# A change to a kernel

A Trainium2 kernel in raw Bass. Each change is traced through the code before it is run; then its result is given, and at the end why.

## The inputs

From the reference program:

~~~python
D_MODEL = 1024
BATCH = 1
SEQ = 256
DEPTH = 2
N_MEM = 256
D_FF = 2816
EPS = 1e-6
GLA_HEADS = 4
GLA_DK = D_MODEL // 2 // GLA_HEADS
GLA_DV = D_MODEL // GLA_HEADS
GLA_GATE_RANK = 16
GLA_GATE_TAU = 16.0
GLA_CHUNK = 64
MLA_HEADS = 8
MLA_Q_RANK = 384
MLA_KV_RANK = 256
MLA_NOPE = 128
MLA_ROPE = 64
MLA_DV = 128
ROPE_BASE = 10000.0
Q_BLOCK = 128
MEM_HEADS = 4
MEM_DH = 128
MEM_Q_WIDTH = MEM_HEADS * MEM_DH
MIX_WIDTH = D_MODEL + MEM_Q_WIDTH
GLA_WIDTHS = (GLA_HEADS * GLA_DK, GLA_HEADS * GLA_DK, GLA_HEADS * GLA_DV,
              GLA_GATE_RANK, GLA_HEADS * GLA_DV, MEM_Q_WIDTH)
GLA_IN = sum(GLA_WIDTHS)
GLA_SPLITS = tuple(int(c) for c in np.cumsum(GLA_WIDTHS)[:-1])
MLA_WIDTHS = (MLA_Q_RANK, MLA_KV_RANK, MLA_ROPE, MEM_Q_WIDTH)
MLA_IN = sum(MLA_WIDTHS)
MLA_SPLITS = tuple(int(c) for c in np.cumsum(MLA_WIDTHS)[:-1])
N_GLA = (DEPTH + 1) // 2
N_MLA = DEPTH // 2
DEPTH_2 = 1
D_MIX = D_MODEL
D_LRU = D_MIX // 2
LRU_HEADS = 8
CONV_WIDTH = 4
LRU_C = 8.0
def setup_inputs(seed=0):
    out = dict(first_inputs(seed))
    for name, value in second_inputs(seed + 1).items():
        if name != "x":
            out[name + "_2"] = value
    return out
def setup_inputs(seed=0):
    import zlib
    import numpy as np
    out = dict(_drawn_inputs(seed))
    spreads = {}
    factors = {'ffn1_norm': 3.083,
     'ffn2_norm': 3.936,
     'mem_norm': 7.709,
     'memq_norm': 8.0,
     'memk_norm': 8.0,
     'gla_out_norm': 4.093,
     'mla_q_norm': 8.0,
     'mla_kv_norm': 8.0,
     'mla_qn_norm': 8.0,
     'mla_qr_norm': 8.0,
     'mla_kn_norm': 8.0,
     'mla_kr_norm': 8.0,
     'norm1_g_2': 4.01,
     'conv_b_2': 3.542,
     'lru_ba_f_2': 29.041,
     'lru_bx_f_2': 27.014,
     'lru_ba_b_2': 33.028,
     'lru_bx_b_2': 21.443,
     'norm2_g_2': 4.974,
     'normf_g_2': 22.856}
    for name, (base, spread) in spreads.items():
        noise = np.random.default_rng([zlib.crc32(name.encode()), seed]).standard_normal(out[name].shape)
        drawn = base * np.exp(spread * noise) if base else spread * noise
        out[name] = __import__('jax').numpy.asarray(drawn.astype(out[name].dtype))
    for name, factor in factors.items():
        out[name] = (out[name] * factor).astype(out[name].dtype)
    return out
~~~

## The kernel

This version passes the check below. Parts that the changes do not touch are left out, as marked.

~~~python
from contextlib import ExitStack
import concourse.bass as bass
from concourse import mybir
import numpy as np
ALU = mybir.AluOpType
ACT = mybir.ActivationFunctionType
AX = mybir.AxisListType
F32 = mybir.dt.float32
F32R = mybir.dt.float32r
BF16 = mybir.dt.bfloat16
I32 = mybir.dt.int32
P = 128
D = 1024
KD = D // P
T = 256
TT = T // P
# ... lines 17 to 19 left out
CW = 256
NCH = FF // CW
N_EVEN, N_ODD = (NCH + 1) // 2, NCH // 2
NFFN = 4
# ... lines 24 to 28 left out
MEMW = EH * EDH
CAT = (D + MEMW) // P
DL = 512
CT = DL // P
CONV = 4
LRU_C = 8.0
# ... lines 35 to 46 stand in the diff
    for name, n in names:
        VROW[name] = at
        at += n
    return at
NVA = _pack([("ffn1", 16), ("ffn2", 16), ("mix", 16), ("mem", 16), ("norm1", 8), ("norm2", 8), ("gla_b", 4),
# ... lines 52 to 58 stand in the diff
    c = np.zeros((P, NCONST), np.float32)
    i = np.arange(P)
    c[:, C_ID:C_ID + P] = np.eye(P)
    c[:, C_ONES:C_ONES + P] = 1.0
    c[:, C_BLK:C_BLK + P] = (i[:, None] // ROPE) == (i[None, :] // ROPE)
# ... lines 64 to 94 left out
def program(nc, A, out):
    ctx = ExitStack()
    with ctx:
        def sem(name):
            return ctx.enter_context(nc.semaphore(name))
# ... lines 100 to 104 left out
        keep, keep_at = place("keep", 52736 - 10 * SLOT - ARENA)
# ... lines 106 to 114 left out
        xT = words(KD * T).rearrange("p (k t) -> p k t", k=KD)
        xn = words(TT * D).rearrange("p (t d) -> p t d", t=TT)
# ... lines 117 to 120 left out
        memhat = words(KD * T).rearrange("p (k t) -> p k t", k=KD)
        memT = words(KD * T).rearrange("p (k t) -> p k t", k=KD)
        cst = words(NCONST)
        ident, ones = cst[:, C_ID:C_ID + P], cst[:, C_ONES:C_ONES + P]
# ... lines 125 to 130 stand in the diff
        small = words(256)
        rrow = words(T)
        x = xnT.rearrange("p k t -> p (k t)").rearrange("p (t d) -> p t d", t=TT)
        sq = xn.rearrange("p t d -> p (t d)")
        xs = sq.rearrange("p (k t) -> p k t", k=KD)
        up_sb = sq[:, 2 * T:4 * T].rearrange("p (j t) -> p j t", j=2)
        rcol = small[:, 28:30]
# ... lines 138 to 153 left out
        ps = ctx.enter_context(nc.psum_tensor("ps", [P, 8, HALF], F32))
        def bank(b):
            return ps[:, b, :]
        ybank = ps[:, 4:8, :].rearrange("p (t h) n -> p t h n", t=TT)
        def yT(k):
            return ps[:, 4 + k // 2, (k % 2) * T:(k % 2 + 1) * T]
# ... lines 160 to 203 left out
        x_ready = sem("x_ready")
# ... lines 205 to 209 left out
        wout_used = sem("wout_used")
        tile_done = sem("tile_done")
        act_out = sem("act_out")
        dve_out = sem("dve_out")
# ... lines 214 to 218 left out
        y_bank = sem("y_bank")
        nsq_done = sem("nsq_done")
# ... lines 221 to 223 left out
        r_done = sem("r_done")
# ... lines 225 to 271 left out
        four_low = sem("four_low")
        odd_zero = sem("odd_zero")
        four_fold = sem("four_fold")
        lru_full = sem("lru_full")
# ... lines 276 to 282 stand in the diff
        r_exp = sem("r_exp")
        r_aff = sem("r_aff")
        onehot_ready = sem("onehot_ready")
        gx_done = sem("gx_done")
        gx_half = sem("gx_half")
        xe_half = sem("xe_half")
        moe_ready = [sem(f"moe_ready{i}") for i in range(WIDES)]
        moe_used = sem("moe_used")
        xe_ready = sem("xe_ready")
# ... lines 292 to 308 left out
        def plan(name, bnk, eng):
            count[eng] += 1
            where[name] = (len(order), bnk, eng, count[eng])
            order.append(name)
        def done(name):
            return where[name][0] + 1
        def out_of(name):
            _, _, eng, n = where[name]
            return (act_out if eng == "act" else dve_out), n
        def tbank(name):
            return bank(where[name][1])
# ... lines 320 to 428 left out
            plan(f"lg{i}", 4 + i, "dve")
        for i in range(CT):
            plan(f"fa{i}", i, "dve")
        for i in range(CT):
            plan(f"fb{i}", i, "act")
# ... lines 434 to 443 stand in the diff
        prev, seen = {}, {}
        for name in order:
            b = where[name][1]
            prev[name] = seen.get(b)
# ... lines 448 to 464 left out
        def mix_slot_free(eng, n):
# ... lines 466 to 468 left out
            if what.startswith("wout"):
                i = (*WOUT, WOUT2)[int(what[-1])].index(i)
                eng.wait_ge(wout_used, (0, CAT // 2, CAT)[("wout0", "wout1", "wout2").index(what)] + i + 1)
# ... lines 472 to 487 left out
            eng.wait_ge(tile_done, done(task))
# ... lines 489 to 538 left out
        def flat(ap):
            return ap.rearrange("p a b -> p (a b)")
# ... lines 541 to 544 left out
        PAR = (0, 0, 1, 1)
# ... lines 546 to 588 left out
        ehid, ehT = [flat(xT)[:, i * HALF:(i + 1) * HALF] for i in (2, 3)]
        esilu = ehid
        eout = flat(xT)[:, 0:2 * HALF].rearrange("p (h n) -> p h n", h=2)
        E0 = 8 * SLOT
        aff = v3(E0, TT, NE)
        slot_rows = v3(E0 + 32, TT, NE + 1)
        S1 = v3(E0 + 72, TT, CAP)
        sge = v3(E0 + 136, TT, P)
        pe_T = v3(E0 + 392, TT, P)
        work = rrow
# ... lines 599 to 605 stand in the diff
        sel, mean_part = cst[:, C_SEL:C_SEL + NE + 1], cst[:, C_PART:C_PART + CAP]
        gain2 = small[:, 240:240 + KD]
        mhalf = small[:, 248:248 + TT]
        mem_rows = slot(8).rearrange("p (t d) -> p t d", t=TT)
# ... lines 610 to 616 left out
        def filled(f, c, b):
            before = sum(N_EVEN if PAR[g] == b else N_ODD for g in range(f))
            return before, c - (b ^ PAR[f])
        def gu_landed(eng, f, c, b):
            before, k = filled(f, c, b)
            eng.wait_ge(gu_ready[b], 32 * (before + 1) - 16 * (b == 0) + k * 16)
        def dn_landed(eng, f, c, b):
            before, k = filled(f, c, b)
            eng.wait_ge(dn_ready[b], 16 * (before + 1) + k * 8)
        @block.sync
        def _(sp):
            def w8(w, c0, n):
                return w.rearrange("(k p) n -> p k n", p=P)[:, :, c0:c0 + n]
            def gu_loads(f, c, b):
# ... lines 631 to 633 left out
                if f % 2 and isinstance(c, int) and c == 1:
                    sp.wait_ge(wout_used, (3, CAT // 2 + 3)[f // 2])
# ... lines 636 to 639 left out
            def dn_load(f, c, b):
                wd = A[f"ffn{f % 2 + 1}_w_down"][f // 2]
                after(sp, dn_used, f, c)
                if f % 2 and isinstance(c, int) and c == 1:
                    sp.wait_ge(wout_used, (CAT // 2, CAT)[f // 2])
# ... lines 645 to 649 left out
            def ffn_loads(f):
                p = PAR[f]
                if f == 0:
                    gu_loads(0, 0, p)
                    sp.dma_start(cst[:, P:NCONST], A["const"][:, P:NCONST]).then_inc(const_loaded, 16)
# ... lines 655 to 743 left out
            for i in range(12):
# ... lines 745 to 760 left out
                if i in (5, 7, 8, 9):
                    sp.wait_ge(wout_used, CAT + (1, None, 2, 3, 4)[i - 5])
# ... lines 763 to 781 left out
            for t in range(TT):
                for h, ready in ((1, out_done), (0, out_act)):
                    sp.wait_ge(ready, t + 1)
                    sp.dma_start(out[0][t * P:(t + 1) * P, h * HALF:(h + 1) * HALF],
                                 xn[:, t, h * HALF:(h + 1) * HALF]).then_inc(stored, 16)
# ... lines 787 to 800 left out
        pieces = []
# ... lines 802 to 837 left out
        E_1 = ("e1", EH, False, D // P, 160, EH)
        M_1 = ("m", MH, True, 0, 96, 2 * EH)
        def stat(at, h, i):
            return small[:, at + 8 * h + i:at + 8 * h + i + 2]
        def lru_bufs(dr):
            i_ = (mixT, memhat)[dr]
            return (memT, memhat)[dr][:, 0:CT, :], i_[:, CT:KD, :], (mixH, mixT)[dr][:, 0:CT, :], xs[:, CT * dr:CT * (dr + 1), :]
        @block.tensor
        def _(pe):
            def begin(name):
                if prev[name] is not None:
                    pe.wait_ge(*out_of(prev[name]))
            def end(ins):
                ins.then_inc(tile_done, 1)
            def fed(n, b):
                pe.wait_ge(xnT_dve, 4 * n + b + 1)
            def mean_square(n, to):
                pe.wait_ge(sum_done, n + 1)
                return pe.matmul(to[:, 0:T], mean, sq[:, 0:T], start=True, stop=True)
            def zero_y():
                for b in range(4, 8):
                    pe.matmul(bank(b), zero_bf[0:1, 0:P], zero_bf[0:1, :], start=True, stop=False,
                              skip_group_check=True)
            def ffn(f):
# ... lines 862 to 867 left out
                def gate_up_first(b):
                    if f:
                        pe.wait_ge(gu_split, NCH * f * 2 + 2)
                    for k in range(KD if f else 0):
                        if k % 2 == 0:
                            fed(n, k // 2)
                        for j in range(2):
                            for i in range(2):
                                y = ps[:, 2 * b + j, i * T:(i + 1) * T]
                                for m, (w_, x_) in enumerate(terms(b, i, j, k)):
                                    ins = pe.matmul(y, w_, x_, start=(k == i == m == 0), stop=(k == KD - 1 and m == 2),
                                                    skip_group_check=True)
                    for m, i in () if f else ((0, 0), (1, 0), (0, 1), (1, 1), (2, 0), (2, 1)):
# ... lines 881 to 886 left out
                        for k in range(KD):
# ... lines 888 to 893 left out
                            for j in range(2):
                                w_, x_ = terms(b, i, j, k)[m]
# ... lines 896 to 898 left out
                    if f:
                        mean_square(n, bank(4)).then_inc(rsum_done, 1)
# ... lines 901 to 994 left out
            def piece(name):
                _, sq, _, vals, m, _ = pieces[piece_no[name]]
# ... lines 997 to 1006 left out
            def head_turn(kind, h):
                tag, n, causal_, _, _, before = kind
                begin(f"{tag}.tr{h}")
                pe.wait_ge(pn_done, before + h + 1)
# ... lines 1011 to 1017 left out
            def head_values(kind, values, h):
                tag, n, causal_, _, _, before = kind
                begin(f"{tag}.pv{h}")
                pe.wait_ge(*out_of(f"{tag}.tr{h}"))
                for mt in range(TT):
                    q0 = P if causal_ and mt else 0
                    ins = pe.matmul(tbank(f"{tag}.pv{h}")[:, q0:T], values[:, mt, h * P:(h + 1) * P],
                                    pT[:, h % 2, mt * T + q0:(mt + 1) * T], start=(mt == 0), stop=(mt == 1),
                                    skip_group_check=True)
# ... lines 1027 to 1050 left out
            def project_split(L, first, last):
                for n in range(first, last):
                    s = WOUT[L][n]
                    pe.wait_ge(cat_split, L * CAT // 2 + n + 1)
                    w = weights((f"wout{L}", s), 2)
                    for d in range(KD):
                        for j in range(2):
                            k = 2 * s + j
                            wh, wl = [part[:, j, d * P:(d + 1) * P] for part in w]
                            c_h, c_l = [hi(c)[:, k, :] for c in (catT_hi, catT)]
                            for m, (c_, w_) in enumerate(((c_h, wh), (c_l, wh), (c_h, wl))):
                                ins = pe.matmul(yT(d), w_, c_, start=(n == 0 and d % 2 == j == m == 0),
                                                stop=(n == CAT // 2 - 1 and j == 1 and m == 2), skip_group_check=True)
                        if n == CAT // 2 - 1 and d in (1, 3, 5):
# ... lines 1065 to 1082 stand in the diff
            for _ in range(4):
                pe.matmul(bank(0)[:, 0:P], ident, ident, start=True, stop=True)
            for t in range(TT):
                pe.wait_ge(x_loaded[t], 16)
                for k in range(KD):
                    ins = pe.transpose(yT(k)[:, t * P:(t + 1) * P], xn[:, t, k * P:(k + 1) * P], ident)
# ... lines 1089 to 1304 left out
            for i in range(CT):
                begin(f"fa{i}")
                even_, odd_ = tbank(f"fa{i}")[:, 0:P], tbank(f"fa{i}")[:, P:2 * P]
                pe.matmul(even_, four[:, i, 0:P], fc[:, 0:P], start=True, stop=True, skip_group_check=True)
                pe.matmul(odd_, fodd[:, i, :], fc[:, P:2 * P], start=False, stop=False, skip_group_check=True)
                end(pe.matmul(odd_[0:1, :], four[:, i, P:P + 1], fc[:, 0:P], start=False, stop=True, skip_group_check=True))
            for i in range(CT):
                begin(f"fb{i}")
                pe.wait_ge(*out_of(f"fa{i}"))
                for m in range(2):
                    ins = pe.matmul(tbank(f"fb{i}")[:, 0:T], fab[:, i, m * P:(m + 1) * P], fc[:, 2 * P + m * T:2 * P + (m + 1) * T],
                                    start=(m == 0), stop=(m == 1))
                end(ins)
# ... lines 1318 to 1332 stand in the diff
                return ins
            def rows_back(t, h):
                begin(f"xr{2 * t + h}")
                for k in range(4):
# ... lines 1337 to 1354 stand in the diff
                ins = pe.matmul(tbank("ls")[:, t * (NE + 1):(t + 1) * (NE + 1)], parts[:, t * P:(t + 1) * P], sel,
# ... lines 1356 to 1362 stand in the diff
                ins = pe.transpose(tbank("s0")[:, t * P:(t + 1) * P], aff[:, t, 0:1].broadcast_to([P, P]), ident)
            end(ins)
            begin("aft")
# ... lines 1366 to 1376 stand in the diff
                for t in range(TT):
                    ins = pe.transpose(tbank("slt")[:, t * NE:(t + 1) * NE], work[0:NE, t * P:(t + 1) * P],
                                       ident[0:NE, 0:NE])
                end(ins)
            def counted():
                begin("cum")
                pe.wait_ge(tri_ready, 1)
                pe.wait_ge(*out_of("slt"))
                for i, (t, m, of) in enumerate(((0, tri, 0), (1, ones, 0), (1, tri, 1))):
                    ins = pe.matmul(tbank("cum")[:, t * NE:(t + 1) * NE], m, mask[:, of, :], start=(i == 0), stop=(i != 1),
# ... lines 1387 to 1392 stand in the diff
                        b = bank(2) if first and k >= 2 else bank(1)
# ... lines 1394 to 1400 stand in the diff
            def combine(e, h, tiles=range(TT)):
                pe.wait_ge((eo_act, eo_dve)[h], e + 1)
                for t in tiles:
                    ins = pe.matmul(ybank[:, t, h, :], pe_T[:, t, :], eout[:, h, :], start=False, stop=False,
                                    skip_group_check=True)
                    ins.then_inc(y_done if h == 0 or t == 0 else cmb_done, 1)
            def expert(e, n0, q, first=False, third=False):
                def landed_wide(i):
                    n = n0 + i
                    pe.wait_ge(moe_ready[wide_of(n)], 16 * load_turn(n) + (36 // RING * 16 * q if q is not None else 0))
                    return wide(wide_of(n))
                if first:
                    gather(e)
                if q is not None:
                    pe.wait_ge(xe_ready, e + 1)
                for i in range(8):
                    half = i // 4
                    if i == 0 and q is None:
# ... lines 1419 to 1425 stand in the diff
                    if i == 4 and q is not None:
                        pe.wait_ge(peT_ready, e)
                    w = landed_wide(i).rearrange("p (k n) -> p k n", k=2)
                    for kk in range(2):
                        k = 2 * (i % 4) + kk
                        for j in range(NJ):
# ... lines 1432 to 1439 stand in the diff
                                       ehid.rearrange("p (q b) -> p b q", b=4)[:, b, :], ident)
                ins.then_inc(tr_done, 1)
                pe.wait_ge(sge_ready, e + 1)
                for t in range(TT):
                    ins = pe.transpose(bank(1)[:, t * P:(t + 1) * P], sge[:, t, :], ident)
                ins.then_inc(tr_done, 1)
                if q is not None:
# ... lines 1447 to 1454 left out
                for i in range(8, 12):
# ... lines 1456 to 1469 left out
                    if third and i < 11:
                        for _ in range(2 if i == 8 else 1):
                            pe.matmul(bank(0), ident, xn[:, 0, 0:HALF], start=True, stop=True)
                if not third:
# ... lines 1474 to 1480 stand in the diff
                    expert(3 * q + 1 + r, 12 + 12 * r, q, first=(r == 0), third=(r == 2))
        @block.scalar
        def _(act):
# ... lines 1484 to 1488 left out
            def feed(n, late=True):
                gname, g0 = GAINS[n]
                for b in range(4):
                    act.wait_ge(x_ready, 4 * n + b + 1)
                    if late:
                        for k in (2 * b, 2 * b + 1):
                            ins = act.activation(hi(xnT)[:, k, :], xT[:, k, :], ACT.Copy, scale=vcol(gname, g0 + k))
                        ins.then_inc(xnT_act, 1)
                    squares(b)
            def squares(b):
                act.activation(sq[:, b * 2 * T:(b + 1) * 2 * T], flat(xT[:, 2 * b:2 * b + 2, :]),
                               ACT.Square).then_inc(nsq_done, 1)
            def root(of):
                act.activation(rrow, of, ACT.Sqrt, bias=epsc).then_inc(r_root, 1)
# ... lines 1503 to 1534 left out
            def ffn(f):
# ... lines 1536 to 1539 left out
                if f == 0:
# ... lines 1541 to 1543 left out
                    for t in range(TT):
                        act.activation(memT[:, 4 * t:4 * t + 4, :], mem_rows[:, t, :], ACT.Square,
                                       accum_out=small[:, 18 + t:19 + t]).then_inc(mem_ssq, 1)
                act.wait_ge(rsum_done, f + 1)
                root(bank(4)[:, 0:T])
                if f == 0:
                    act.wait_ge(mem_ssq, 2)
                    act.activation(small[:, 18:20], small[:, 18:20], ACT.Sqrt, bias=epsc, scale=1.0 / D).then_inc(mem_ssq, 1)
# ... lines 1552 to 1595 left out
            def piece_squares(name):
                i = piece_no[name]
                _, sq, _, vals, _, _ = pieces[i]
# ... lines 1599 to 1604 left out
            def piece_log(name):
                i = piece_no[name]
                _, _, rs, vals, _, inv = pieces[i]
# ... lines 1608 to 1611 left out
            def piece_root(name):
                _, _, rs, vals, _, _ = pieces[piece_no[name]]
# ... lines 1614 to 1626 left out
            def head_exp(kind, i):
                tag, n, causal_, _, at, before = kind
# ... lines 1629 to 1634 left out
            def head_copy(kind, h):
                tag, n, causal_, _, at, before = kind
# ... lines 1637 to 1725 left out
            def gla_squares():
                for t in range(TT):
                    for h in range(GH):
# ... lines 1729 to 1731 left out
                        act.activation(gt1[:, h, :], o_rows[:, t, h * GDV:(h + 1) * GDV], ACT.Square,
                                       accum_out=small[:, 32 + 4 * t + h:33 + 4 * t + h]).then_inc(go_ssq, 1)
# ... lines 1734 to 1829 left out
            act.wait_ge(wout_used, CAT // 2 + 1)
# ... lines 1831 to 1837 left out
            act.dma_start(gain2, A["norm2_g_2"].rearrange("(p k) -> p k", k=KD)).then_inc(gain2_loaded, 16)
# ... lines 1839 to 1850 left out
            for dr in range(2):
# ... lines 1852 to 1856 left out
                act.activation(flat(b_), flat(a_), ACT.Square).then_inc(l_sq, 1)
# ... lines 1858 to 1866 left out
            act.activation(small[:, 46:47], epsc, ACT.Gelu_apprx_tanh)
# ... lines 1868 to 1870 left out
                act.activation(gel[:, i, :], gel[:, i, :], ACT.Gelu_apprx_tanh).then_inc(gel_done, 1)
            for h in range(2):
                split_mix(("wout2", WOUT2[2 + h]))
# ... lines 1874 to 1887 stand in the diff
            def expert(e, first):
                act.wait_ge(moe_used, 12 * e + 4)
                act.activation(esilu, bank(0), ACT.Silu).then_inc(es_done, 1)
                act.wait_ge(tr_done, 2 * e + 1)
                act.activation(ehT, bank(0), ACT.Copy).then_inc(hT_ready, 1)
                act.wait_ge(dn_half, e + 1)
                if not first:
                    act.wait_ge(cmb_done, e)
                act.activation(eout[:, 0, :], bank(2), ACT.Copy).then_inc(eo_act, 1)
# ... lines 1897 to 1900 left out
            for n, (h, t) in enumerate((h, t) for h in range(2) for t in range(TT)):
                act.wait_ge(*((cmb_done, NE) if h and t else (y_done, 3 * NE - 2 + n)))
                act.activation(xn[:, t, h * HALF:(h + 1) * HALF], ybank[:, t, h, :], ACT.Square,
                               accum_out=small[:, 16 + 2 * h + t:17 + 2 * h + t]).then_inc(ssq_done, 1)
                if h:
# ... lines 1906 to 1908 left out
                    act.activation(ssq, ssq, ACT.Sqrt, bias=small[:, 16 + t:17 + t], scale=1.0 / D).then_inc(root_done, 1)
            for t in range(TT):
                act.wait_ge(z_done, t + 1)
                act.wait_ge(r_done, NFFN + 3 + t)
                act.activation(xn[:, t, 0:HALF], xn[:, t, 0:HALF], ACT.Copy, scale=small[:, 18 + t:19 + t]).then_inc(out_act, 1)
        @block.vector
        def _(dve):
# ... lines 1916 to 1927 left out
            def take(n, b, factor):
                xs_, y_ = xT[:, 2 * b:2 * b + 2, :], ps[:, 4 + b, :].rearrange("p (k t) -> p k t", k=2)
                if n == 0:
                    dve.wait_ge(x_turned, b + 1)
                    dve.tensor_copy(xs_, y_).then_inc(x_ready, 1)
                else:
                    dve.wait_ge(*y_waits(n)[b])
                    dve.scalar_tensor_tensor(out=xs_, in0=y_, scalar=factor, in1=xs_, op0=ALU.mult,
                                             op1=ALU.add).then_inc(x_ready, 1)
            def feed(n, factor):
                for b in range(4):
                    take(n, b, factor)
                    if b:
                        low(n, b - 1, xT)
                low(n, 3, xT)
# ... lines 1943 to 1945 left out
            def normed(n):
                inverse(n).then_inc(dve_out, 1)
                dve.wait_ge(*out_of(f"R{n}"))
                for b in range(4):
                    dve.tensor_tensor(xs[:, 2 * b:2 * b + 2, :], xT[:, 2 * b:2 * b + 2, :],
                                      rrow.unsqueeze(1).broadcast_to([P, 2, T]), ALU.mult).then_inc(xs_done, 1)
                for b in range(4):
                    low(n, b, xs)
            def split_gu(f, c, b):
                for i in range(2):
                    dve.wait_ge(gu_hi, (c + NCH * f) * 2 + i + 1)
                    dve.tensor_tensor(hi(slot(3 * b + i)), slot(3 * b + i), as32(w_hi(f, b, i)), ALU.subtract).then_inc(gu_split, 1)
            def split_dn(f, c, b):
                dve.wait_ge(dn_hi, c + NCH * f + 1)
                dve.tensor_tensor(hi(slot(3 * b + 2)), slot(3 * b + 2), as32(w_hi(f, b, 2)), ALU.subtract).then_inc(dn_split, 1)
            def split_mix(key):
                dve.wait_ge(mix_hi, split_no[key] + 1)
                dve.tensor_tensor(hi(mslot(key)), mslot(key), as32(mix_hi_part(key)), ALU.subtract).then_inc(mix_split, 1)
# ... lines 1964 to 2057 left out
            def norm_pieces(names):
                for name in names:
                    i = piece_no[name]
                    _, _, rs, vals, _, _ = pieces[i]
# ... lines 2062 to 2066 left out
            def head_max(kind, i):
                tag, n, causal_, cat0, at, before = kind
# ... lines 2069 to 2078 left out
            def head_norm(kind, h):
                tag, n, causal_, cat0, at, before = kind
# ... lines 2081 to 2244 left out
            def squares(name):
                i = piece_no[name]
                _, sq_, _, vals, _, _ = pieces[i]
                for part in parts_of(name):
                    dve.wait_ge(*out_of(part))
                dve.wait_ge(tile_done, done(pieces[i - 2][0]))
                n_ = vals[0][0].shape[-1]
                for j, (v, _) in enumerate(vals):
                    ins = dve.tensor_tensor(sq_[:, j * n_:(j + 1) * n_], v, v, ALU.mult)
                ins.then_inc(sq_done, 1)
# ... lines 2255 to 2363 left out
            def input_gated(dr):
                i_ = lru_bufs(dr)[1]
                dve.wait_ge(*out_of(f"li{dr}3"))
                dve.tensor_tensor(flat(i_), flat(i_), flat(conv), ALU.mult).then_inc(l_ic, 1)
# ... lines 2368 to 2373 left out
            def scaled_input(dr):
# ... lines 2375 to 2377 left out
                dve.tensor_tensor(flat(b_), flat(b_), flat(i_), ALU.mult).then_inc(l_mul, 1)
            def scans(dr, h):
                r_, i_, a_, b_ = lru_bufs(dr)
                dve.wait_ge(l_mul, dr + 1)
                for i in (2 * h, 2 * h + 1):
# ... lines 2383 to 2385 left out
                    dve.tensor_tensor_scan(o, a1, b1, 0.0, ALU.mult, ALU.add).then_inc(l_scan, 1)
            def gated_half(h):
                hf, hb = [lru_bufs(dr)[0][:, 2 * h:2 * h + 2, :] for dr in range(2)]
                dve.wait_ge(l_scan, 4 * h + 4)
                dve.tensor_tensor(hf, hf, hb, ALU.add).then_inc(l_sum, 1)
# ... lines 2391 to 2393 left out
            def low_half(h):
                hf = lru_bufs(0)[0][:, 2 * h:2 * h + 2, :]
                dve.wait_ge(lru_high, h + 1)
                dve.tensor_tensor(hi(mixT)[:, 2 * h:2 * h + 2, :], hf, as32(mixH)[:, 2 * h:2 * h + 2, :], ALU.subtract).then_inc(lru_out, 1)
            def fold():
                dve.wait_ge(odd_zero, 1)
                dve.wait_ge(*out_of("fo3"))
                first, mirrored = four[:, :, 1:P], four[:, :, P + 1:T][:, :, ::-1]
                dve.tensor_tensor(fodd[:, :, 1:P], first, mirrored, ALU.subtract).then_inc(four_fold, 1)
                dve.wait_ge(four_fold, 1)
                dve.tensor_tensor(first, first, mirrored, ALU.add).then_inc(four_fold, 1)
            for i in (5, 2):
                split_mix(("win2", i))
            dve.wait_ge(*out_of("R6"))
            dve.reciprocal(rrow, rrow).then_inc(r_done, 1)
            dve.wait_ge(r_done, NFFN + 1)
# ... lines 2410 to 2440 left out
            split_mix(("wout2", WOUT2[2]))
            scans(1, 1)
            gated_half(1)
# ... lines 2444 to 2452 stand in the diff
            dve.tensor_scalar(rcol.unsqueeze(2), both[:, :, NE:NE + 1], EPS, None, ALU.add).then_inc(r_eps, 1)
            dve.tensor_reduce(small[:, 40:42], both[:, :, 0:NE], AX.X, ALU.max, negate=True).then_inc(dve_out, 1)
            dve.wait_ge(*out_of("ls"))
            dve.tensor_tensor(aff, both[:, :, 0:NE], small[:, 40:42].unsqueeze(2).broadcast_to([P, TT, NE]),
                              ALU.add).then_inc(r_max, 1)
            dve.wait_ge(r_exp, 1)
            link(dve.reciprocal(small[:, 44:46], small[:, 42:44]))
# ... lines 2460 to 2481 stand in the diff
                if r == 0:
                    dve.wait_ge(tile_done, done("aft"))
                else:
                    src = w_
                link(dve.max(m8, src))
                ins = dve.match_replace(w_, m8, src, -1.0)
                if r == 0:
                    ins.then_inc(dve_out, 1)
                    dve.wait_ge(*out_of("aft"))
                elif r < CAP // 8 - 1:
                    link(ins)
                else:
                    ins.then_inc(r_work, 1)
            def places():
                dve.wait_ge(tile_done, done("slt"))
                dve.tensor_scalar(flat(mask), tbank("slt")[:, 0:TT * NE], -1.0, None, ALU.is_equal).then_inc(dve_out, 1)
                dve.wait_ge(*out_of("slt"))
                dve.wait_ge(tile_done, done("cum"))
                dve.scalar_tensor_tensor(out=slot_rows[:, :, 0:NE], in0=tbank("cum")[:, 0:TT * NE].rearrange("p (t e) -> p t e", t=TT),
                                         scalar=1.0, in1=mask, op0=ALU.add, op1=ALU.mult).then_inc(dve_out, 1)
            def tokens(e):
                dve.wait_ge(gx_done, e + 1)
                dve.tensor_tensor(xe, bank(1)[:, T:2 * T].rearrange("p (k s) -> p k s", k=KD),
                                  gain2.unsqueeze(2).broadcast_to([P, KD, CAP]), ALU.mult).then_inc(xe_ready, 1)
            def onehot(e):
                dve.tensor_tensor(S1, slot_rows[:, :, bass.ds(e, 1)].broadcast_to([P, TT, CAP]),
                                  iota.unsqueeze(1).broadcast_to([P, TT, CAP]), ALU.is_equal).then_inc(onehot_ready, 1)
            def expert(e, before=True, ahead=False, own=False):
# ... lines 2510 to 2515 left out
                dve.tensor_tensor(ehid, esilu, bank(1), ALU.mult).then_inc(eh_done, 1)
                if ahead:
                    dve.wait_ge(gx_done, e + 2)
                else:
                    dve.wait_ge(tr_done, 2 * e + 2)
                if before:
                    dve.wait_ge(cmb_done, e)
                dve.tensor_copy(flat(pe_T), bank(1)[:, 0:TT * P]).then_inc(peT_ready, 1)
                if ahead:
                    tokens(e + 1)
# ... lines 2526 to 2531 stand in the diff
            dve.wait_ge(gain2_loaded, 16)
# ... lines 2533 to 2544 stand in the diff
            with dve.Fori(0, 5) as q:
                for r in range(3):
                    expert(3 * q + 1 + r, ahead=(r < 2), own=(r == 0))
            dve.wait_ge(normf_loaded, 16)
            for t in range(TT):
                dve.wait_ge(ssq_done, t + 1)
                dve.tensor_scalar(small[:, 16 + t:17 + t], small[:, 16 + t:17 + t], 1.0 / D, EPS, ALU.mult,
                                  ALU.add).then_inc(bias_done, 1)
                dve.tensor_tensor(xn[:, t, 0:HALF], ybank[:, t, 0, :], normf[:, 0:HALF], ALU.mult).then_inc(z_done, 1)
            for t in range(TT):
                root = small[:, 18 + t:19 + t]
                dve.wait_ge(root_done, t + 1)
                dve.reciprocal(root, root).then_inc(r_done, 1)
                dve.wait_ge(r_done, NFFN + 3 + t)
# ... lines 2559 to 2561 left out
        def _(pool):
# ... lines 2563 to 2568 left out
            def split_mix(key):
                pool.wait_ge(mix_hi, split_no[key] + 1)
                pool.wait_ge(mix_split, split_no[key])
                for c in range(0, SLOT, CW):
                    part = slice(c, c + CW)
# ... lines 2574 to 2576 left out
            def norm_sum(n):
                for b in range(1, 4):
                    pool.wait_ge(nsq_done, 4 * n + b + 1)
                    pool_link(pool.tensor_tensor(sq[:, 0:2 * T], sq[:, 0:2 * T], sq[:, 2 * b * T:2 * (b + 1) * T], ALU.add))
                pool.tensor_tensor(sq[:, 0:T], sq[:, 0:T], sq[:, T:2 * T], ALU.add).then_inc(sum_done, 1)
            def mem_gain(L):
# ... lines 2583 to 2586 left out
                pool.tensor_tensor(hi(memT), memT, as32(memH), ALU.subtract).then_inc(memT_done, 1)
# ... lines 2588 to 2596 left out
            pool.wait_ge(tile_done, done("mv0.11"))
# ... lines 2598 to 2620 left out
            pool.wait_ge(lw_zero, 1)
            for m, name in enumerate(("lru_wa_f_2", "lru_wx_f_2", "lru_wa_b_2", "lru_wx_b_2")):
                for h in range(2):
                    src = A[name].rearrange("(c h) i j -> h i c j", h=2)[h]
# ... lines 2625 to 2630 stand in the diff
            pool.tensor_tensor(rw[:, :, 0:NE], rw[:, :, 0:NE], vec[:, VROW["norm2"]:VROW["norm2"] + KD].unsqueeze(2).broadcast_to([P, KD, NE]),
                               ALU.mult).then_inc(rwg_done, 1)
            pool.memset(mhalf, -0.5).then_inc(mhalf_set, 1)
            pool.wait_ge(mhalf_set, 1)
            pool.wait_ge(r_eps, 1)
            pool.tensor_tensor(rcol, rcol, mhalf, ALU.pow).then_inc(r_done, 1)
            def gates(e):
                pool.wait_ge(onehot_ready, e + 1)
                for t in range(TT):
                    ins = pool.tensor_tensor(sge[:, t, :].rearrange("p (j s) -> p j s", s=CAP),
# ... lines 2641 to 2647 left out
def vectors(v):
    def rows(key):
# ... lines 2650 to 2674 left out
    host.update(const=constants(), rope=rope_constants(), four=fourier_constants(), vecs=vectors(host))
# ... lines 2676 to 2684 left out
~~~

## The check

Each version is built for the chip and then run in the instruction-level simulator with its race detector on. The run must end, and the outputs must be finite and agree with the reference within bounds. A version can fail by a data race, a semaphore race, a deadlock, NaN or inf, wrong values, a read of memory that it has not written, or a refusal by the build. The simulator fills memory that was never written with NaN and refuses most reads of bytes that still belong to an earlier tile.

## Change 1, to the kernel above

~~~diff
--- before.py
+++ after.py
@@ -35,12 +35,12 @@
 NE, CAP, FE = 16, 32, 2048
 WIDES = 11
 RING = 9
-WARM = 3
 NJ = P // CAP
 SLOT = 2048
 FFN_SLOTS = 6
 MIX_SLOTS = 4
 NEG = -1.0e30
+TIE = -2.0 ** -126
 VROW = {}
 def _pack(names):
     at = 0
@@ -52,7 +52,7 @@
              ("memq", 2), ("memk", 2), ("mlaq", 3), ("mlakv", 2), ("qn", 1), ("kn", 1), ("kr", 1), ("qr", 1),
              ("conv_w", 16), ("conv_b", 4)])
 NVB = _pack([("ba_f", 4), ("ba_b", 4), ("bx_f", 4), ("bx_b", 4), ("lam_f", 4), ("lam_b", 4)])
-C_ID, C_ONES, C_BLK, C_ROT, C_CAUSAL, C_GMASK, C_IOTA, C_PIDX, C_EPS, C_MEAN, C_SEL, C_PART = 0, 128, 256, 384, 512, 640, 768, 800, 801, 802, 930, 947
+C_ID, C_ONES, C_BLK, C_ROT, C_GMASK, C_CAUSAL, C_MEAN, C_IOTA, C_PIDX, C_EPS, C_SEL, C_PART = 0, 128, 256, 384, 512, 640, 768, 896, 928, 929, 930, 947
 NCONST = 979
 NFOUR = 256 + 2 * T
 def constants():
@@ -125,6 +125,7 @@
         blk, rotm = cst[:, C_BLK:C_BLK + P], cst[:, C_ROT:C_ROT + P]
         causal, gmask = cst[:, C_CAUSAL:C_CAUSAL + P], cst[:, C_GMASK:C_GMASK + P].bitcast(I32)
         mean = cst[:, C_MEAN:C_MEAN + P]
+        earlier = cst[:, C_GMASK:C_MEAN + P]
         iota, pidx, epsc = cst[:, C_IOTA:C_IOTA + CAP], cst[:, C_PIDX:C_PIDX + 1], cst[:, C_EPS:C_EPS + 1]
         vec = words(NVA + NVB)
         lam8 = words(8)
@@ -276,7 +277,7 @@
         lru_high = sem("lru_high")
         lru_out = sem("lru_out")
         tri_ready = sem("tri_ready")
-        low_ready = sem("low_ready")
+        earlier_ready = sem("earlier_ready")
         rank_part = sem("rank_part")
         r_work = sem("r_work")
         r_max = sem("r_max")
@@ -434,10 +435,10 @@
         plan("lo", 0, "dve")
         plan("ls", 3, "dve")
         plan("xr0", 4, "act")
-        plan("xr1", 5, "act")
+        plan("xr2", 6, "act")
         plan("s0", 3, "dve")
         plan("aft", 0, "dve")
-        plan("xr2", 6, "act")
+        plan("xr1", 5, "act")
         plan("xr3", 7, "act")
         plan("slt", 3, "dve")
         plan("cum", 3, "dve")
@@ -599,7 +600,6 @@
         parts = view(E0 + 136, T)
         mask = v3(E0 + 520, TT, NE)
         tri = view(E0 + 392, P)
-        low_mask = rrow[:, 0:P]
         normf = view(E0 + 648, D)
         xe = v3(E0 + 648 + D, KD, CAP)
         rw = cst[:, C_BLK:C_BLK + 2 * P].rearrange("p (k e) -> p k e", k=KD)
@@ -1065,18 +1065,23 @@
                             ins.then_inc(y_bank, 1)
                     ins.then_inc(wout_used, 1)
             def project_out():
+                def yo(d):
+                    return yT(d) if d < KD - 1 else bank(2)[:, 0:T]
                 for n, s in enumerate(WOUT2):
                     pe.wait_ge(*((four_low, 2 * n + 2) if n < 2 else (lru_out, n - 1)))
                     w = weights(("wout2", s), 2)
                     for d in range(KD):
+                        if n == 0 and d == KD - 1:
+                            pe.wait_ge(*out_of("fb2"))
+                            pe.wait_ge(four_low, 3)
                         for j in range(2):
                             k = 2 * s + j
                             wh, wl = [part[:, j, d * P:(d + 1) * P] for part in w]
                             m_h, m_l = [hi(part)[:, k, :] for part in (mixH, mixT)]
                             for m, (m_, w_) in enumerate(((m_h, wh), (m_l, wh), (m_h, wl))):
-                                ins = pe.matmul(yT(d), w_, m_, start=(n == 0 and d % 2 == j == m == 0),
+                                ins = pe.matmul(yo(d), w_, m_, start=(n == j == m == 0 and (d % 2 == 0 or d == KD - 1)),
                                                 stop=(n == 3 and j == 1 and m == 2), skip_group_check=True)
-                        if n == 3 and d in (1, 3, 5):
+                        if n == 3 and d in (1, 3, 5, 6):
                             ins.then_inc(y_bank, 1)
                     ins.then_inc(wout_used, 1)
             pe.wait_ge(ident_loaded, 16)
@@ -1318,15 +1323,15 @@
             pe.wait_ge(*out_of("lg3"))
             project_out()
             pe.wait_ge(rwg_done, 1)
-            def logits(b):
-                pe.wait_ge(x_ready, 4 * 7 + b + 1)
-                for k in (2 * b, 2 * b + 1):
+            def logits(part, rows):
+                pe.wait_ge(x_ready, 4 * 7 + part + 1)
+                for k in rows:
                     g = k % 4 * CAP
                     pe.matmul(tbank("lo")[g:g + CAP, 0:T], rw[:, k, :], xT[:, k, :], start=(k < 4), stop=False,
                               skip_group_check=True)
-            def mean_squares(b):
-                pe.wait_ge(nsq_done, 4 * 7 + b + 1)
-                for k in (2 * b, 2 * b + 1):
+            def mean_squares(part, rows):
+                pe.wait_ge(nsq_done, 4 * 7 + part + 1)
+                for k in rows:
                     g = k % 4 * CAP
                     ins = pe.matmul(tbank("lo")[g:g + CAP, 0:T], mean_part, sq[:, k * T:(k + 1) * T], start=False,
                                     stop=(k >= 4), skip_group_check=True)
@@ -1337,18 +1342,17 @@
                     ins = pe.matmul(tbank(f"xr{2 * t + h}")[:, k * P:(k + 1) * P], xT[:, 4 * h + k, t * P:(t + 1) * P],
                                     ident, start=(k == 0), stop=False, skip_group_check=True)
                 end(ins)
-            def keep_warm(n):
-                for _ in range(n):
-                    pe.matmul(bank(2)[:, 0:P], ident, ident, start=True, stop=True)
             begin("lo")
-            logits(0)
-            logits(1)
-            mean_squares(0)
-            mean_squares(1)
-            logits(2)
-            mean_squares(2)
-            logits(3)
-            end(mean_squares(3))
+            logits(0, (0, 1))
+            logits(1, (2, 3))
+            mean_squares(0, (0, 1))
+            mean_squares(1, (2, 3))
+            logits(2, (4, 5))
+            mean_squares(2, (4, 5))
+            logits(3, (6,))
+            mean_squares(3, (6,))
+            logits(4, (7,))
+            end(mean_squares(4, (7,)))
             begin("ls")
             pe.wait_ge(*out_of("lo"))
             for t in range(TT):
@@ -1356,7 +1360,7 @@
                                 start=(t == 0), stop=True, skip_group_check=True)
             end(ins)
             rows_back(0, 0)
-            rows_back(0, 1)
+            rows_back(1, 0)
             begin("s0")
             pe.wait_ge(r_aff, 1)
             for t in range(TT):
@@ -1366,11 +1370,7 @@
             for t in range(TT):
                 ins = pe.transpose(tbank("aft")[0:NE, t * P:(t + 1) * P], aff[:, t, :], ident)
             end(ins)
-            rows_back(1, 0)
-            rows_back(1, 1)
-            keep_warm(WARM)
-            for i in range(4):
-                pe.wait_ge(*out_of(f"xr{i}"))
+            rows_back(0, 1)
             def chosen():
                 begin("slt")
                 pe.wait_ge(r_work, 1)
@@ -1387,6 +1387,9 @@
                                     skip_group_check=True)
                 end(ins)
             def gather(e, pieces=range(KD), first=False):
+                if first and pieces[0] in (0, 4):
+                    for i in ((0, 2), (1, 3))[pieces[0] // 4]:
+                        pe.wait_ge(*out_of(f"xr{i}"))
                 pe.wait_ge(onehot_ready, e + 1)
                 for k in pieces:
                     for t in range(TT):
@@ -1394,7 +1397,7 @@
                         ins = pe.matmul(b[:, T + k * CAP:T + (k + 1) * CAP], xn[:, t, k * P:(k + 1) * P], S1[:, t, :],
                                         start=(t == 0 and k in (0, 2 if first else 0)), stop=(t == TT - 1),
                                         skip_group_check=True)
-                    if first and k == 1:
+                    if first and k in (1, 3):
                         ins.then_inc(gx_half, 1)
                     if k == KD - 1:
                         ins.then_inc(gx_done, 1)
@@ -1419,7 +1422,12 @@
                         pe.wait_ge(*out_of("aft"))
                         pe.wait_ge(xe_half, 1)
                     if i == 1 and q is None:
+                        gather(0, range(3, 4), first=True)
+                        rows_back(1, 1)
+                        pe.wait_ge(xe_half, 2)
+                    if i == 2 and q is None:
                         gather(0, range(4, KD), first=True)
+                        chosen()
                         pe.wait_ge(xe_ready, 1)
                     if i == 0 and q is not None:
                         pe.wait_ge(hT_ready, e)
@@ -1432,8 +1440,8 @@
                             ins = pe.matmul(ps[j * CAP:(j + 1) * CAP, half, :], xe[:, k, :],
                                             w[:, kk, j * HALF:(j + 1) * HALF], start=(k == 0), stop=(k == KD - 1))
                     ins.then_inc(moe_used, 1)
-                    if q is None and i in (1, 2):
-                        (chosen, counted)[i - 1]()
+                    if q is None and i == 2:
+                        counted()
                 pe.wait_ge(eh_done, e + 1)
                 for b in range(4):
                     ins = pe.transpose(bank(0)[:, b * P:(b + 1) * P],
@@ -1474,7 +1482,7 @@
                     pe.wait_ge(peT_ready, e + 1)
                 combine(e, 0, (1,) if third else range(TT))
                 combine(e, 1)
-            gather(0, range(4), first=True)
+            gather(0, range(3), first=True)
             expert(0, 0, None)
             with pe.Fori(0, 5) as q:
                 for r in range(3):
@@ -1874,14 +1882,19 @@
                 act.wait_ge(lru_full, h + 1)
                 act.activation(hi(mixH)[:, 2 * h:2 * h + 2, :], lru_bufs(0)[0][:, 2 * h:2 * h + 2, :], ACT.Copy).then_inc(lru_high, 1)
             act.activation(small[:, 46:47], epsc, ACT.Exp)
-            feed(7, late=False)
+            for b in range(3):
+                act.wait_ge(x_ready, 4 * 7 + b + 1)
+                squares(b)
+            for k in (KD - 2, KD - 1):
+                act.wait_ge(x_ready, 4 * 7 + k - 2)
+                act.activation(sq[:, k * T:(k + 1) * T], xT[:, k, :], ACT.Square).then_inc(nsq_done, 1)
             act.wait_ge(r_max, 1)
             act.wait_ge(r_done, NFFN + 2)
             for t in range(TT):
                 ins = act.activation(aff[:, t, :], aff[:, t, :], ACT.Exp, scale=rcol[:, t:t + 1],
                                      accum_out=small[:, 42 + t:43 + t])
             ins.then_inc(r_exp, 1)
-            for i in range(4):
+            for i in (0, 2, 1, 3):
                 by_k = xn[:, i // 2, :].rearrange("t (k c) -> t k c", k=KD)[:, :, (i % 2) * P // 2:(i % 2 + 1) * P // 2]
                 evac(f"xr{i}", by_k, tbank(f"xr{i}").rearrange("t (c k) -> t k c", k=KD),
                      scale=rcol[:, i // 2:i // 2 + 1])
@@ -2444,9 +2457,13 @@
             low_half(1)
             split_mix(("wout2", WOUT2[3]))
             dve.tensor_scalar(tri, causal, -1.0, None, ALU.is_lt).then_inc(tri_ready, 1)
-            dve.tensor_scalar(low_mask, causal, -1.0, None, ALU.is_ge).then_inc(low_ready, 1)
-            for b in range(4):
+            dve.wait_ge(tri_ready, 1)
+            dve.tensor_scalar(causal, causal, -1.0, TIE, ALU.is_ge, ALU.mult).then_inc(earlier_ready, 1)
+            for b in range(3):
                 take(7, b, 1.0)
+            for k, y_ in ((KD - 2, yT(KD - 2)), (KD - 1, bank(2)[:, 0:T])):
+                dve.wait_ge(*((y_bank, 3 * 6 + 4) if k < KD - 1 else (wout_used, CAT + KD // 2)))
+                dve.tensor_tensor(xT[:, k, :], y_, xT[:, k, :], ALU.add).then_inc(x_ready, 1)
             evac("lo", parts)
             both = tbank("ls")[:, 0:TT * (NE + 1)].rearrange("p (t e) -> p t e", t=TT)
             dve.wait_ge(tile_done, done("ls"))
@@ -2460,22 +2477,14 @@
             dve.tensor_tensor(aff, aff, small[:, 44:46].unsqueeze(2).broadcast_to([P, TT, NE]),
                               ALU.mult).then_inc(r_aff, 1)
             def first_places():
-                s0, junk = tbank("s0")[:, 0:T], flat(xe)
-                dve.wait_ge(low_ready, 1)
+                s0 = tbank("s0")[:, 0:T]
+                dve.wait_ge(earlier_ready, 3)
                 dve.wait_ge(tile_done, done("s0"))
-                for t in range(TT):
-                    own, same = aff[:, t, 0:1], small[:, 48 + t:49 + t]
-                    dve.scalar_tensor_tensor(out=junk[:, t * P:(t + 1) * P], in0=s0[:, t * P:(t + 1) * P], scalar=own, in1=low_mask,
-                                             op0=ALU.is_equal, op1=ALU.mult, accum_out=same).then_inc(rank_part, 1)
-                dve.wait_ge(rank_part, 1)
-                dve.tensor_scalar(flat(sge), s0, aff[:, 0, 0:1], small[:, 48:49], ALU.is_gt, ALU.add,
-                                  accum_out=slot_rows[:, 0, 0:1]).then_inc(rank_part, 1)
-                dve.wait_ge(rank_part, 2)
-                dve.tensor_scalar(junk[:, 0:P], s0[:, 0:P], aff[:, 1, 0:1], small[:, 49:50], ALU.is_ge, ALU.add,
-                                  accum_out=small[:, 50:51]).then_inc(rank_part, 1)
-                dve.wait_ge(rank_part, 4)
-                dve.tensor_scalar(junk[:, P:T], s0[:, P:T], aff[:, 1, 0:1], small[:, 50:51], ALU.is_gt, ALU.add,
-                                  accum_out=slot_rows[:, 1, 0:1]).then_inc(dve_out, 1)
+                for t, junk in enumerate((sge, xe)):
+                    before = earlier[:, P * (1 - t):P * (1 - t) + T]
+                    ins = dve.scalar_tensor_tensor(out=flat(junk), in0=s0, scalar=aff[:, t, 0:1], in1=before, op0=ALU.subtract,
+                                                   op1=ALU.is_gt, accum_out=slot_rows[:, t, 0:1])
+                    ins.then_inc(*((dve_out, 1) if t else (rank_part, 1)))
             m8 = small[0:NE, 56:64]
             def best(r):
                 w_, src = work[0:NE, :], tbank("aft")[0:NE, 0:T]
@@ -2526,6 +2535,7 @@
                 dve.wait_ge(moe_used, 12 * e + 12)
                 dve.tensor_copy(eout[:, 1, :], bank(3)).then_inc(eo_dve, 1)
             first_places()
+            dve.wait_ge(rank_part, 1)
             dve.wait_ge(*out_of("s0"))
             onehot(0)
             best(0)
@@ -2533,12 +2543,14 @@
             dve.wait_ge(gx_half, 1)
             dve.tensor_tensor(xe[:, 0:2, :], bank(1)[:, T:T + 2 * CAP].rearrange("p (k s) -> p k s", s=CAP),
                               gain2[:, 0:2].unsqueeze(2).broadcast_to([P, 2, CAP]), ALU.mult).then_inc(xe_half, 1)
-            for r in range(1, CAP // 8):
-                best(r)
-            dve.wait_ge(gx_done, 1)
-            dve.tensor_tensor(xe[:, 2:KD, :], bank(2)[:, T + 2 * CAP:2 * T].rearrange("p (k s) -> p k s", s=CAP),
-                              gain2[:, 2:KD].unsqueeze(2).broadcast_to([P, KD - 2, CAP]),
-                              ALU.mult).then_inc(xe_ready, 1)
+            best(1)
+            best(2)
+            for k0, k1, gathered, taken in ((2, 4, (gx_half, 2), xe_half), (4, KD, (gx_done, 1), xe_ready)):
+                dve.wait_ge(*gathered)
+                dve.tensor_tensor(xe[:, k0:k1, :], bank(2)[:, T + k0 * CAP:T + k1 * CAP].rearrange("p (k s) -> p k s", s=CAP),
+                                  gain2[:, k0:k1].unsqueeze(2).broadcast_to([P, k1 - k0, CAP]), ALU.mult).then_inc(taken, 1)
+                if k0 == 2:
+                    best(3)
             places()
             dve.wait_ge(*out_of("cum"))
             expert(0, before=False)
@@ -2625,6 +2637,9 @@
                     pool.dma_start(lw[64 * h:64 * (h + 1), m, :, 64 * h:64 * (h + 1)], src).then_inc(lw_loaded, 16)
             pool.wait_ge(x_ready, 28)
             norm_sum(6)
+            pool.wait_ge(tile_done, done("R6"))
+            pool.memset(earlier[:, 0:P], TIE).then_inc(earlier_ready, 1)
+            pool.memset(earlier[:, 2 * P:3 * P], 0.0).then_inc(earlier_ready, 1)
             pool.memset(ul[:, :, 0:2], 0.0).then_inc(upad, 1)
             pool.memset(ul[:, :, 2 + T:4 + T], 0.0).then_inc(upad, 1)
             pool.wait_ge(router_loaded, 16)
~~~

### Trace

1. Hunks in order.
 - `WARM` goes, `TIE = -2.0 ** -126` comes.
 - Constant columns are permuted: GMASK 512, CAUSAL 640, MEAN 768, IOTA 896, PIDX 928, EPS 929.
 - `earlier = cst[:, 512:896]`, 384 columns.
 - Semaphore `low_ready` becomes `earlier_ready`; `low_mask` goes.
 - Plan order: xr0 (bank 4), xr2 (6), s0, aft, xr1 (5), xr3 (7).
 - `project_out` sends d=7 to `bank(2)[:, 0:T]`.
 - `logits`/`mean_squares` run in five parts.
 - `rows_back` is reordered, `keep_warm` is dropped, and the xr waits move into `gather`.
 - Gather pieces become 0-2, 3, 4-7; `chosen` moves before i=2.
 - Act squares for k=6,7 are split, and the evac order is 0,2,1,3.
 - DVE: `causal` is rewritten in place, the take of k=6,7 is split, `first_places` is rewritten, `xe` is taken in three parts.
 - Pool sets two blocks of `earlier`.

2. Constant layout. GMASK 512..640, CAUSAL 640..768, MEAN 768..896, IOTA 896..928, PIDX 928, EPS 929, SEL 930..947, PART 947..979. NCONST=979 holds and nothing overlaps. All named uses go through C_ names. The load `cst[:, P:NCONST]` is one DMA and does not depend on the order.

3. Pool memsets of GMASK and MEAN. Pool waits `tile_done >= done("R6")`. `mean` is read by `mean_square`, whose last use is norm 6, producing R6; norm 7 uses `mean_part`, at C_PART. PE completes in order, so earlier readers are done too. `gmask` is read in the GLA layer, long before R6. Its readers on DVE fed xT through x_ready 28, which Pool also awaits; norm 6 depends on that whole residual. `rw` occupies `C_BLK:C_BLK+2P` = 256..512, BLK and ROT, which stay adjacent and clear of 512. Closed.

4. `causal` in place on DVE: `tri` reads causal, `dve.wait_ge(tri_ready, 1)`, then causal is written as (causal >= -1)*TIE. Other readers of causal are the MLA head code, earlier on DVE. Does `tri` at E0+392 stay as before? Yes. DVE instruction: fp32 in place, same element in and out, exact overlap. The mask: tri marks causal < -1, with tri as lhsT [row t', col t], meaning t' < t should count; so causal[p, c] is NEG for c > p. causal >= -1 is then c <= p, and times TIE gives TIE at c <= p, 0 (possibly -0) at c > p.

5. Meaning of `earlier`: block 0 all TIE, block 1 TIE where c <= p, block 2 zero. For t=0: `before = earlier[:, 128:384]` = [tri TIE, 0]. For t=1: `earlier[:, 0:256]` = [TIE, tri TIE]. The op gives (s0 - own) > before, summed. When s0 > own it counts. When equal, 0 > -2^-126 is true, so c <= p counts, including c = p itself. When equal and before=0 it is not counted. When s0 < own, s0 - own must not lie in (-2^-126, 0): the difference of affinities near 1e-2 is at least about 1e-9, and -2^-126 is the smallest normal. So tokens are ranked 1-based including self. The old code: same = sum(equal*low_mask) with low_mask causal>=-1, self included, plus count greater; also 1-based. `slot_rows` for other experts is (cum+1)*mask with strict tri, likewise 1-based. Agreement.

6. What of accum_out semantics on `scalar_tensor_tensor`? The removed code used accum_out on the same instruction with op1=mult and received a sum. For scalar_tensor_tensor with op1 `is_gt`, does the accumulator still add? The old form with op1=mult needed a sum, so the accumulation is not op1. It is add here too on that evidence. The Trainium skill does not say.

7. `earlier_ready` reaching 3: two Pool increments and one DVE increment; the wait for 3 is met only by all. Pool increments before `r_eps`: order is memsets, upad, router, rwg, so no cycle; the memsets come early.

8. `first_places` writes junk into sge and xe. sge at E0+136..392 overlaps `parts` (E0+136, T), whose reader is the "ls" matmul. DVE waited `tile_done` done("ls"). Both junk writes are T=256 wide; `flat(xe)` is 8*32=256. The second accum goes to slot_rows[:,1,0:1], signalled by dve_out. Then `dve.wait_ge(rank_part, 1)` and `out_of("s0")` precede `onehot(0)`. Does s0's dve plan get one dve_out increment? Yes. xe is later rewritten by DVE after gx_half, ordered by the dve_out wait.

9. dve_out counting. The DVE plans from "lo": lo (evac), ls (tensor_reduce), s0, aft, slt, cum. Code order on DVE: lo, ls, s0, best(0) = aft, places gives slt then cum. The plan order keeps s0, aft, slt, cum. Act plan order: xr0, xr2, xr1, xr3 matches evac order (0,2,1,3). tile_done order on PE: lo, ls, xr0, xr2 by `rows_back(0,0)`, `rows_back(1,0)` (2t+h: 0, then 2), s0, aft, xr1 by `rows_back(0,1)`, then xr3 by `rows_back(1,1)` at i=1, then slt at i=2. All match.

10. Project_out to bank 2. d=7 starts with n=0, j=0, m=0: start=True. Prior users of bank 2: fa2 (dve) then fb2 (act), covered by `out_of("fb2")`. `four_low` 3 adds the low part. Does d=7 accumulate alone? Yes, bank 2 gets no other matmul until gather with `first and k >= 2`. d=6 uses bank 7 columns 0:256, started by d%2==0, its own zero region. Before, d=7 shared bank 7. Are fa/fb of any bank still open? fb2's wait is printed. Could `lg`'s plans on banks 4..7 matter? Unchanged.

11. A cycle through four_low >= 3? n=0 already waits `four_low` 2. WOUT2 n=1 waits 4. The third increment comes from Act/DVE work on fb2, which PE has issued before lg. If DVE's third half needed wout_used it would cycle, but at n=1 the wait for 4 comes after wout_used n=0 only. Act waits `wout_used, CAT // 2 + 1`; the count of n=0 with L=2 is CAT+1. `sp` waits at CAT+1 for i=5, on the load queue. The four_low work sits between "fb" evacs and low splits on engines whose lines are left out; fb2 evac precedes fb3's and neither printed line needs wout_used CAT+1.

12. y_bank: before, d in (1,3,5) gave 3 per project, 9 for three. Now n==3 d=6 gives a fourth. DVE waits `3 * 6 + 4` = 22 for d=6. Previous take(7,2) used y_waits(7), presumably 18+b+1. Projects y_bank: four FFNs plus two mix projects before = 6 × 3 = 18; this is the seventh. 19,20,21 then 22 for d=6. Single PE source. For d=7 the wait is `wout_used, CAT + KD // 2` = 12+4 = 16: wout0 6, wout1 6, wout2 4. Good. x_ready reaches 28+3, then k=6 → 32, k=7 → 33. Act waits 4*7+k-2: k=6 gives 32, k=7 gives 33. PE `logits(3)` 32, `logits(4)` 33. nsq_done 28+3+2=33; PE waits 32 and 33. nothing else reads x_ready beyond 28 at norm 8 in the printed lines.

13. Bank 2 hazard: DVE reads bank 2 for k=7, PE next writes bank 2 in `gather` k=2, within pieces range(3). PE passed logits(4), x_ready 33, after that read. Good. PE read of xr: `rows_back` h=0 covers k 0..3; xn columns after rearrangement: by_k takes c in a 64-column half, k-interleaved, over `xn[:, t, :]` as (k c), so xr{2t+h} writes half-columns of every k block.

14. That matters: `by_k` = xn viewed as [k=8, c=128], with `c` from (i%2)*64 to 64 more. With tbank viewed "(c k)", k=8. So xr0 supplies columns 0..63 of every block k, and xr1 columns 64..127. Gather of piece k reads `xn[:, t, k*P:(k+1)*P]`, all 128 columns. The new gather waits for pieces[0]==0 only on xr0 and xr2, so pieces 0..3 read columns 64..127 that xr1 and xr3 write.

15. Is that ordered otherwise? xr3's matmul is issued at i=1 by `rows_back(1, 1)`, after `gather(0, range(3))` and `range(3, 4)`. So in every schedule gather of pieces 0-3 reads xn[:,1, k*128+64..] before Act writes xr3 there. Correction check: `rearrange("t (k c) -> t k c", k=KD)` gives k outer with c of 128; slice `[:, :, 0:64]`. gain2 loads "(p k) -> p k", index p*8+k, so a k block of the rearranged xn holds d = p*8+k, interleaved, confirming that each gathered block needs all p from both halves.

16. What do those bytes hold? xn[:,1,...] earlier held sq, the squares for norm 7, via `sq = xn...`: finite, written. The mean-square reads of sq are done. So PE reads stale squares, finite; Act then writes xn while PE's read is ordered only by the xr3 production: PE matmul xr3 follows the gathers in queue, so for xr3 write-after-read is ordered and no race appears. For xr1: PE issues `rows_back(0,1)` before the gather, and Act's evac of xr1 writes xn[:,0, k*128+64..] with no wait by gather(0, range(3)) or range(3,4). Act runs xr1 after xr2's evac, while the gather waits only `onehot_ready` 1 from DVE. Does onehot imply xr1? It depends on s0, not Act's xr1. So Act's write and PE's read are unordered: a data race on every schedule for the detector.

17. Remaining, briefly: xe_half goes 1 then 2; gx_half 1 (k=1), 2 (k=3). DVE before best(1), best(2) has no cycle. `chosen` at i=2 waits r_work from best(3), which follows gx_half 2. Fine.

18. Ranking: the xr1 evacuation against the gather of pieces 0-3 lacks ordering in the printed code, and the values of expert 0 would also be wrong. A detector that stops on unordered accesses meets the race first, before any output comparison. Forecast: data race.

Verdict before the run: it fails with a data race (chance of passing: 6 in 100).

### Result

The version failed with a data race.

~~~text
RaceCondition: Single-core race (core 0)
READ(keep) without proper synchronization with prior op WRITE(keep) which is Activation instruction #572, but this READ is only synchronized with Activation instructions through #571.
Prior Instruction I-8950 : ACT Activation wait:S[tile_done]>=227 out=[dt.float32@keep_set+2112:[[13928, 128], [128, 8], [1, 64]]] in=[dt.float32@ps_set+2560:[[4096, 128], [1, 8], [8, 64]], 0, dt.float32@keep_set+13444:[[13928, 128], [1, 1]], 0] func=ActivationFunctionType.Copy  update:S[act_out]++1
Current Instruction I-7164 :  PE Matmult wait:S[onehot_ready]>=1 out=[dt.float32@ps_set+768:[[4096, 128], [1, 32]]] in=[dt.float32@bulk_set+36936:[[38808, 128], [1, 32]], dt.float32@keep_set+2048:[[13928, 128], [1, 128]]] start_tensor_calc=True stop_tensor_calc=False tile_size=(128, 128) tile_position=(0, 0) 
~~~

## Trying a fix

Steps 14 to 16 found this fault. PE I-7164 reads `keep` from 2048, piece 0 of `xn[:, 0]`, synchronized through Activation #571, the xr2 copy; #572, I-8950, writes from 2112, the upper half that xr1 supplies. Every piece needs xr0 to xr3, so all four copies must precede piece 0.

~~~diff
--- before.py
+++ after.py
@@ -1372,4 +1372,5 @@
             end(ins)
             rows_back(0, 1)
+            rows_back(1, 1)
             def chosen():
                 begin("slt")
@@ -1388,6 +1389,6 @@
                 end(ins)
             def gather(e, pieces=range(KD), first=False):
-                if first and pieces[0] in (0, 4):
-                    for i in ((0, 2), (1, 3))[pieces[0] // 4]:
+                if first and pieces[0] == 0:
+                    for i in (0, 2, 1, 3):
                         pe.wait_ge(*out_of(f"xr{i}"))
                 pe.wait_ge(onehot_ready, e + 1)
@@ -1424,5 +1425,4 @@
                     if i == 1 and q is None:
                         gather(0, range(3, 4), first=True)
-                        rows_back(1, 1)
                         pe.wait_ge(xe_half, 2)
                     if i == 2 and q is None:
~~~

PE issues the xr3 matmuls before it waits for the four copies, so the wait can end, and `tile_done` still follows the plan xr1, xr3, slt. Every piece then reads whole rows of `xn`, and the later combines also follow all four reads of banks 4 to 7. What remains is what the race hid: the sum taken with `op1=ALU.is_gt`, and the new order of `chosen`, `counted` and `best(3)`, which shows no cycle. Chance of passing: 88 in 100.

The patched version passed the check.

The pass confirms that four copies before piece 0 remove the race, and that nothing hidden behind it fails; the patched version was not run on a chip. The patch cures the fault. All four copies must have ended before piece 0, but the four waits are all on `act_out`, and `xr3` has the highest count, so the wait for `xr3` alone covers the other three. It gives up the split wait, pieces 0 to 3 ahead of xr1 and xr3, and the xr3 matmuls inside `expert`. The other hunks were not tested one by one.

## Why change 1 failed

The deciding rule is that a read must be ordered after every write whose bytes it needs. It comes from the message and from the columns in `by_k`. Before the change, PE waited in a loop on `xr0` to `xr3` ahead of any gather.

A chip would be harmed (not run). The Trainium skill's architecture overview calls unsynchronised access by engines a real hazard. Apart from the race, the failing version issued xr3's matmuls after pieces 0 to 3 on PE, so those pieces always read old columns of `xn[:, 1]`.

The trace in hindsight. Steps 14 to 16 decided it. Step 16 is loose in "the gather waits only `onehot_ready` 1", since step 14 had already named its waits on xr0 and xr2. Step 12 is false in "nothing else reads x_ready beyond 28": Act's squares and PE's `logits` also wait at 29, 30 and 31. Step 11 is false in "issued before lg": the plans put the `lg` tiles before `fa` and `fb`. What counts there is that PE issues `fb2` before `project_out`. Step 12's y_bank count of 18 and step 11's freedom from a cycle rested partly on left-out lines; step 6's summing accumulator was inferred from the removed code. The patched version keeps those pieces, so for the simulator the pass settles all three. The stale xr3 columns that step 15 named are gone there, since `rows_back(1, 1)` and the four waits come before piece 0.

To carry over. When one wait on several producers is split per consumer piece, map each producer's written columns onto each piece; here the halves run within every k block, so splitting the waits by k left half of each of blocks 0..3 uncovered.
